# A change to a kernel

A Trainium2 kernel in Tile. Each change is traced through the code before it is run; then its result is given, and at the end why.

## The inputs

From the reference program:

~~~python
D_MODEL = 2048
BATCH = 1
SEQ = 256
DEPTH = 1
DEC_BATCH = 8
DEC_SEQ = 1
PAST_LEN = 2048
PAGE_SIZE = 128
D_MIX = D_MODEL
D_A = D_MIX // 2
D_B = D_MIX - D_A
H_A = 4
DK = D_A // H_A
DV = D_A // H_A
G_B = 8
CONV_W = 3
D_FF = 5504
CHUNK = 64
GATE_CAP = 15.0
EPS = 1e-6
D_IN_TOT = 4 * D_A + 2 * H_A + 3 * D_B
kernel_name = "hymba_mlstm_shortconv_macaron_step"
_drawn_inputs = setup_inputs
def setup_inputs(seed: int = 0) -> dict:
    key = jax.random.key(seed)
    ks = iter(jax.random.split(key, 32))
    f32 = jnp.float32
    def nrm(shape, scale):
        return jax.random.normal(next(ks), shape, f32) * scale
    def gain(shape):
        return 1.0 + nrm(shape, 0.05)
    b_in = jax.random.normal(next(ks), (DEPTH, H_A), f32) * 0.1
    b_fg = 3.0 + jax.random.normal(next(ks), (DEPTH, H_A), f32) * 0.1
    return {
        "x_prompt": nrm((BATCH, SEQ, D_MODEL), 1.0),
        "x_sample": nrm((DEC_BATCH, DEC_SEQ, D_MODEL), 1.0),
        "state_mlstm_C": nrm((DEPTH, DEC_BATCH, H_A, DK, DV), 0.1),
        "state_mlstm_n": nrm((DEPTH, DEC_BATCH, H_A, DK), 0.1),
        "state_mlstm_m": nrm((DEPTH, DEC_BATCH, H_A), 1.0),
        "state_conv": nrm((DEPTH, DEC_BATCH, CONV_W - 1, D_B), 1.0),
        "norm_ffn1": gain((DEPTH, D_MODEL)),
        "ffn1_gate": nrm((DEPTH, D_MODEL, D_FF), D_MODEL ** -0.5),
        "ffn1_up": nrm((DEPTH, D_MODEL, D_FF), D_MODEL ** -0.5),
        "ffn1_down": nrm((DEPTH, D_FF, D_MODEL), D_FF ** -0.5),
        "norm_mix": gain((DEPTH, D_MODEL)),
        "w_in": nrm((DEPTH, D_MODEL, D_IN_TOT), D_MODEL ** -0.5),
        "b_gates": jnp.concatenate([b_in, b_fg], axis=-1),
        "conv_w": nrm((DEPTH, CONV_W, D_B), CONV_W ** -0.5),
        "conv_b": nrm((DEPTH, D_B), 0.02),
        "norm_mlstm": gain((DEPTH, D_A)),
        "norm_conv": gain((DEPTH, D_B)),
        "w_out": nrm((DEPTH, D_MIX, D_MODEL), D_MIX ** -0.5),
        "norm_ffn2": gain((DEPTH, D_MODEL)),
        "ffn2_gate": nrm((DEPTH, D_MODEL, D_FF), D_MODEL ** -0.5),
        "ffn2_up": nrm((DEPTH, D_MODEL, D_FF), D_MODEL ** -0.5),
        "ffn2_down": nrm((DEPTH, D_FF, D_MODEL), D_FF ** -0.5),
        "norm_final": gain((D_MODEL,)),
    }
def setup_inputs(seed=0):
    import zlib
    import numpy as np
    out = dict(_drawn_inputs(seed))
    spreads = {}
    factors = {'conv_b': 4.82, 'norm_mlstm': 3.775, 'norm_ffn2': 3.65}
    for name, (base, spread) in spreads.items():
        noise = np.random.default_rng([zlib.crc32(name.encode()), seed]).standard_normal(out[name].shape)
        drawn = base * np.exp(spread * noise) if base else spread * noise
        out[name] = __import__('jax').numpy.asarray(drawn.astype(out[name].dtype))
    for name, factor in factors.items():
        out[name] = (out[name] * factor).astype(out[name].dtype)
    return out
~~~

## The kernel

This version passes the check below. Parts that the changes do not touch are left out, as marked.

~~~python
from contextlib import ExitStack
import concourse.bass as bass
import concourse.tile as tile
from concourse import mybir
from concourse.masks import make_identity
from concourse._compat import with_exitstack
F32 = mybir.dt.float32
F32R = mybir.dt.float32r
F16 = mybir.dt.float16
BF16 = mybir.dt.bfloat16
AF = mybir.ActivationFunctionType
ALU = mybir.AluOpType
D = 2048
KB = D // 128
SEQ = 256
NS = 8
T = SEQ + NS
DFF = 5504
NFB = DFF // 128
HALVES = (range(0, 22), range(22, NFB))
DA = 1024
NH = 4
HD = 256
EPS = 1e-6
CAP = 15.0
WK = 8
WIDE = 16
# ... lines 28 to 30 left out
SEEN = 16
SUMS = (2.0**20, 2.0**60)
SQUARES = (2.0, 2.0**29)
NSTAT = 224
SPANS = [slice(128, T), slice(0, 128)]
# ... lines 36 to 48 stand in the diff
PAIR_RATIO, TOKEN_RATIO = 2.0**6, 2.0**16
V_N1, V_MIX, V_N2, V_FIN = 0, 16, 32, 48
V_ML, V_NC, V_CB, V_CW = 64, 72, 80, 88
NV = 112
Q, K, V, O, GB, GC, XC = (8 * i for i in range(7))
# ... lines 54 to 56 left out
    return [GC + cb, XC + cb, GB + cb]
MIX_ORDER = "h0 c0 h1 c1 c2 h2 c3 c4 h3 c5 c6 c7 o0 o1 o2 o3 o4 o5 o6 o7".split()
def mix_blocks(item):
    n = int(item[1])
    return {"h": head_blocks, "c": conv_blocks, "o": lambda ob: [O + ob]}[item[0]](n)
# ... lines 62 to 76 stand in the diff
            for j in blocks:
                if sevens and j in GU_SEVEN[layer]:
                    beside((layer, "gu", j), gu[j], KB)
                elif j >= first:
                    add((layer, "g", j), gu[j, 0], KB)
                    add((layer, "u", j), gu[j, 1], KB)
            b0, b1 = blocks[0], blocks[-1] + 1
            for db in range(0, KB, 2):
                both = d[db : db + 2][:, :, b0:b1, :]
                if sevens and db // 2 in DOWN_SEVEN[layer, half]:
                    beside((layer, "dd", half, db), both, b1 - b0)
                else:
                    for i in range(2):
# ... lines 90 to 108 stand in the diff
    return plan
def hymba_step(tc: tile.TileContext, a: dict):
    nc = tc.nc
    with tc.tile_pool(name="shared", bufs=1) as pool:
        bad = pool.tile([1, 1], mybir.dt.int32, name="bad")
        ident = pool.tile([128, 128], F32, name="ident")
        beyond = pool.tile([128, SEQ], F32, name="beyond")
# ... lines 116 to 121 left out
        with tc.If(again == 0, preferred_fallthrough_block=False, label="held") as held:
            pass
        with held.Else():
            step(tc, a, shared)
@with_exitstack
def step(ctx: ExitStack, tc: tile.TileContext, a: dict, shared, bad=None):
    nc = tc.nc
    ident, beyond = shared
    PSUM = bass.MemoryType.PSUM
    half_size = bad is not None
# ... lines 132 to 138 stand in the diff
    hpool = ctx.enter_context(tc.tile_pool(name="hpool", bufs=1))
    xpool = ctx.enter_context(tc.tile_pool(name="xpool", bufs=1))
    wpool = ctx.enter_context(tc.tile_pool(name="wpool", bufs=3))
    tmp = ctx.enter_context(tc.tile_pool(name="tmp", bufs=2))
    psum = ctx.enter_context(tc.tile_pool(name="psum", bufs=4, space=PSUM))
    vecs = const.tile([128, NV], F32, name="vecs")
    h = []
    hpair, hfour = [], []
    for kb in range(0, KB, 4):
        t = hpool.tile([128, 4, T], F32, name=f"h{kb}", tag=f"h{kb}")
        hfour.append(t)
# ... lines 150 to 164 left out
    if half_size:
        for _ in range(WARM):
            idle = psum.tile([128, 512], F32, tag="ps", name="idle", bufs=8)
            nc.tensor.matmul(idle[:, :128], ones16, ones16, start=True, stop=True)
    zeros = const.tile([128, SEQ], F32, name="zeros")
    nc.vector.memset(zeros, 0.0)
    rs, eps = {}, {}
    for n, g in ((D, 1.0 / (sw * sx)), (D, 1.0), (HD, 1.0), (128, 1.0)):
        rs[n, g] = s = (g / (2.0 * n)) ** (1.0 / 3.0)
        eps[n, g] = const.tile([128, 1], F32, name=f"eps{n}_{g}")
        nc.vector.memset(eps[n, g], EPS / (s * s))
# ... lines 176 to 181 stand in the diff
        nc.gpsimd.affine_select(
            beyond, beyond, pattern=[[1, SEQ]], compare_op=ALU.is_gt, fill=0.0, base=0,
            channel_multiplier=-1,
        )
    plan = weight_plan(a, half_size)
    ready = []
    def high(dst, src, scale=1.0):
        if half_size or not isinstance(scale, float):
            nc.scalar.activation(dst, src, AF.Copy, scale=scale)
        else:
            nc.scalar.copy(dst, src)
    def low(dst, src, hi, scale=1.0):
        hi = hi if half_size else hi.bitcast(F32)
        if half_size or not isinstance(scale, float):
            nc.vector.scalar_tensor_tensor(
                dst, src, scale, hi, op0=ALU.mult, op1=ALU.subtract
            )
        else:
            nc.vector.tensor_tensor(dst, src, hi, op=ALU.subtract)
# ... lines 201 to 212 stand in the diff
            parts = wpool.tile([128, WK, 2, 128], PART, tag="w", name="w", bufs=AHEAD + 1)
            raw = raw[:, :, :m]
        if key == "four":
            n = n // several * several
            raw, parts = raw[:, :n], parts[:, :n]
            nc.sync.dma_start(raw.rearrange("p (f k) m -> p f k m", f=several), src)
            pairs = [(raw, parts[:, :, 0], parts[:, :, 1])]
        elif several > 1:
            raw, parts = raw[:, : several * n], parts[:, : several * n]
            nc.sync.dma_start(raw.rearrange("p (g k) m -> p g k m", g=several), src)
            pairs = [(raw, parts[:, :, 0], parts[:, :, 1])]
        else:
            raw, both = raw[:, :n], parts[:, :n]
            nc.sync.dma_start(raw, src)
            pairs = [(raw, both[:, :, 0, :m], both[:, :, 1, :m])]
            if half_size and key == "gates":
                pairs = [
                    (raw[:, :, 32 * g : 32 * g + 16], *(both[:, :, i, 16 * g : 16 * g + 16] for i in range(2)))
                    for g in range(2)
                ]
        lows = []
        for src, h_, l_ in pairs:
# ... lines 235 to 244 stand in the diff
                low(*x)
            ready.append(tile_)
            if tile_[0][1] in ("gu", "dd"):
                sums.append(weight_sums(parts, tile_[3]))
        held.clear()
    sums, spool, rings = [], [None], []
    def small():
        if not rings:
            raws, parts = [], []
            for g in range(2):
                t = spool[0].tile([128, 16 * TH], F32, tag=f"g{g}", name=f"raw{g}")
# ... lines 256 to 264 left out
    def weight_sums(w, n):
# ... lines 266 to 268 left out
        bc = w[:, 1 : 2 * n - 1].rearrange("p (g k) h m -> p g k h m", g=2)[:, :, 0 : 2 * m - 1 : 2]
# ... lines 270 to 276 left out
    def at(delta, fn, *args):
        agenda.setdefault(int(seq[0]) + delta, []).append((fn, args))
    def tick(step=None):
        if step is None:
            seq[0] = int(seq[0]) + 1
        else:
            seq[0] += step
        for fn, args in agenda.pop(seq[0], []):
            fn(*args)
    def bank():
        return psum.tile([128, 512], F32, tag="ps", name="ps", bufs=8)
    def three(ps, wh, wl, xk, first, last):
# ... lines 289 to 322 stand in the diff
        even, odd = (x.rearrange("p (n e) s t -> p e n s t", e=2)[:, e] for e in (0, 1))
        for n, a_, b_, op in (
            (0, odd[:, :, :, left], odd[:, :, :, right], ALU.subtract),
            (1, even[:, :, :, right], odd[:, :, :, right], ALU.subtract),
            (2, out[:, 0], even[:, :, :, right], ALU.add),
            (3, even[:, :, :, left], out[:, 2], ALU.subtract),
# ... lines 329 to 335 stand in the diff
        count, k0 = len(order), 0
        def correct(ps, w, x, first, last):
# ... lines 338 to 348 stand in the diff
            last = k0 + n == count
            for ps, hi, lo in ((one, hi0, lo0), (other, hi1, lo1)):
                for i in range(n):
                    nc.tensor.matmul(
                        ps[:, :T], hi[:, i], xs[i][:, 0], start=(k0 + i == 0), stop=False
# ... lines 354 to 360 stand in the diff
                for i in range(n // 2):
                    first = k0 + i == 0
                    end = last and i == n // 2 - 1 and f in (2, 5, 6)
                    e, o = 2 * i, 2 * i + 1
                    t = forms[k0 // 2 + i]
                    a_, b_, c_ = (hi0[:, e], lo0[:, e]), (hi0[:, o], lo0[:, o]), (hi1[:, e], lo1[:, e])
                    w = (a_, b_, c_, *((s[:, f, i, 0], s[:, f, i, 1]) for f in (1, 0, 2, 3)))[f]
                    ps, rhs, own = (
                        (one[:, left], xs[e][:, :, left], False),
                        (one[:, spare], xs[o][:, :, left], False),
                        (other[:, left], t[:, 3], False),
                        (more[:, TH : 2 * TH], t[:, 0], True),
                        (more[:, 2 * TH : 3 * TH], t[:, 1], False),
                        (more[:, left], t[:, 2], False),
                        (one[:, right], xs[e][:, :, right], False),
# ... lines 376 to 394 stand in the diff
            nc.vector.tensor_tensor(z[:, 1], other[:, :T], z[:, 1], op=ALU.subtract)
            nc.vector.tensor_reduce(
                twins[:, :, next(twin)], y[:, 1:4:2, TH - SEEN :],
                axis=mybir.AxisListType.X, op=ALU.add, apply_absolute_value=True,
            )
        return z, rest
# ... lines 401 to 410 stand in the diff
                    nc.tensor.matmul(
                        ps[32 * c : 32 * c + 32], w[:, k + c, :32],
# ... lines 413 to 458 stand in the diff
        return ps
    def products_by_span(keys, x, order, spans):
        if len(spans) == 1:
            for key in keys:
                yield key, spans[0], product(key, x, order)
            return
        held = {key: [] for key in keys}
        for _ in range(len(ready) + len(plan)):
            if not ready:
                fetch()
            tile_ = ready.pop(0)
            held[tile_[0]].append(tile_)
            fetch()
        for cols in spans:
            for key in keys:
# ... lines 474 to 480 stand in the diff
                            k == len(order) - 1,
                        )
                        k += 1
                    if n_ == 0:
                        tick(0.5)
                yield key, cols, ps
    def products4(x, ahead, squares):
        ps = [bank()[:, :T] for _ in range(4)]
        ahead(FIRST[0])
        fetch()
        for g, (k0, nk, j0, nj) in enumerate(FIRST):
            if g + 1 < len(FIRST):
                ahead(FIRST[g + 1])
# ... lines 494 to 507 stand in the diff
                        nc.tensor.matmul(
                            ps[j0 + j], w[:, nk * j + k, :], x[k0 + k][:, part, :],
                            start=(k0 + k + n == 0), stop=(k0 + k == KB - 1 and n == 2),
                        )
        return ps
    def t264(tag, bufs=2, p=128):
        return tmp.tile([p, T], F32, tag=tag, name=tag, bufs=bufs)
    def split(dst, src, scale):
        high(dst[:, 0, :], src, scale)
        low(dst[:, 1, :], src, dst[:, 0, :], scale)
# ... lines 518 to 528 left out
    def watch(ps, rows=None, scalar=False):
        if half_size:
            j, n = len(stats), ps.shape[-1]
            stats.append(j)
            for r in rows or [slice(0, 128)]:
                if scalar:
                    seen = tmp.tile([128, SEEN], F32, tag="seen", name="seen", bufs=2)
                    nc.scalar.activation(
                        seen[r], ps[r, n - SEEN : n], AF.Abs, accum_out=stat[r, j : j + 1]
                    )
                    continue
                nc.vector.tensor_reduce(
                    stat[r, j : j + 1], ps[r, n - SEEN : n], axis=mybir.AxisListType.X,
                    op=ALU.add, apply_absolute_value=True,
                )
# ... lines 544 to 551 left out
    def watch_tokens(z, j):
        sq = tmp.tile([128, 2, T], BF16, tag="yc", name="tokens", bufs=2)
        nc.scalar.activation(sq, z, AF.Square)
        def rest():
# ... lines 556 to 563 left out
    def judge_pairs(pairs):
        one, other = pairs[:, 0], pairs[:, 1]
        n = one.shape[-1]
        ok = tmp.tile([128, 3, n], F32, tag="okp", name="okp", bufs=1)
# ... lines 568 to 573 left out
        nc.vector.memset(ok[:, 2], 1.0)
        nc.vector.scalar_tensor_tensor(
            ok[:, 2, :3], squares[:, 0::2], TOKEN_RATIO, squares[:, 1::2], op0=ALU.mult,
            op1=ALU.is_ge,
        )
        nc.vector.scalar_tensor_tensor(
            ok[:, 2, 3:7], downs[:, 0], TOKEN_RATIO, downs[:, 1], op0=ALU.mult, op1=ALU.is_ge
        )
        all_ok = const.tile([128, 1], F32, name=f"verdict{len(verdicts)}")
        nc.vector.tensor_reduce(all_ok, ok, axis=mybir.AxisListType.XY, op=ALU.min)
# ... lines 584 to 590 stand in the diff
        )
        all_ok = const.tile([128, 1], F32, name=f"verdict{len(verdicts)}")
        nc.vector.tensor_reduce(all_ok, ok, axis=mybir.AxisListType.X, op=ALU.min)
        verdicts.append(all_ok)
    def rsqrt(out, ssum, n, g=1.0, later=False):
# ... lines 596 to 598 left out
        def part(tag):
            if narrow:
                return tmp.tile([128, NS], F32, tag=tag + "8", name=tag + "8", bufs=2)
# ... lines 602 to 606 left out
        def newton():
# ... lines 608 to 614 left out
            nc.vector.scalar_tensor_tensor(
                out, q[:, :w], 3.0 * n * s * s, y[:, :w], op0=ALU.add, op1=ALU.mult
# ... lines 617 to 620 left out
    def column_sums(*src):
        ps = bank()[:, : src[0].shape[-1]]
        for i, s in enumerate(src):
            nc.tensor.matmul(ps, ones, s, start=(i == 0), stop=(i == len(src) - 1))
        return ps
# ... lines 626 to 632 stand in the diff
        def cut(self, kb):
            g, i = kb // WK, kb % WK
            if i == 0:
                self.groups.append(
                    xpool.tile([128, WK, 2, T], PART, tag=f"x{g}", name=f"x{self.tag}{g}")
                )
            x = self.groups[g][:, i]
            gain = gains[:, self.col + kb : self.col + kb + 1]
            if half_size and self.col == V_N1 and kb == 0:
                nc.vector.tensor_scalar(
                    x[:, 0, :], h[0], vecs[:, self.col : self.col + 1], sx, op0=ALU.mult,
# ... lines 644 to 658 stand in the diff
            side.tensor_tensor(sq, h[kb], h[kb], op=ALU.mult)
            if new:
                self.acc = sq
            else:
                side.tensor_tensor(self.acc, self.acc, sq, op=ALU.add)
        def square_pairs(self, pool, pairs):
            for i in pairs:
                if i % 4 == 0:
                    self.four = pool.tile([128, 4, 2, T], F32, tag=f"f{i // 4}", name=f"sq{i}")
                sq = self.four[:, i % 4]
                nc.scalar.activation(sq, hpair[i], AF.Square)
# ... lines 670 to 690 left out
        def finish(self, *rest):
# ... lines 692 to 695 left out
            self.ssum = column_sums(self.acc, *rest)
            rsqrt(self.r, self.ssum, D, 1.0 / (sw * sx))
            at(2, watch_norm, self.ssum)
    def ffn(layer, norm, done, start=None, end=None):
        with ExitStack() as stack:
            apool = stack.enter_context(tc.tile_pool(name=f"act_{norm.tag}", bufs=1))
            norm.fpool = fpool = stack.enter_context(
                tc.tile_pool(name=f"forms_{norm.tag}", bufs=1)
            )
            early = {}
            sevens = GU_SEVEN[layer] if half_size else []
# ... lines 707 to 714 stand in the diff
                        [128, min(WK, len(HALVES[0]) - i), 2, T], PART, tag=f"a{g}", name=f"a{g}"
                    )
                act[j] = t = groups[g][:, i % WK]
# ... lines 718 to 724 stand in the diff
                if half_size and i in (WK - 1, 2 * WK - 1, n - 1):
                    at(2, act_form, g, groups[g][:, : min(WK, n - WK * g)])
            groups, act_forms = {}, {}
            def act_form(g, x):
                n = x.shape[1] // 2
                room = min(WK, len(HALVES[0]) - WK * g) // 2
                t = spool[0].tile([128, 4, room, 2, TH], PART, tag=f"g{g}", name=f"g{g}")[:, :, :n]
                token_sums(t, x)
                act_forms[g] = [t[:, :, i] for i in range(n)]
            def by_seven(j, i):
                z, rest = join(product_pair((layer, "gu", j), norm.x, norm.forms, range(KB)))
# ... lines 736 to 747 stand in the diff
                act = {}
                def block(i, j):
                    nonlocal first
                    pg = gate_up(j, "g")
# ... lines 752 to 757 stand in the diff
                    sg = t264("tb")
                    nc.scalar.activation(sg, zg, AF.Silu)
                    pu = gate_up(j, "u")
                    zu = t264("tc")
                    nc.vector.tensor_tensor(zu, pu, norm.r, op=ALU.mult)
# ... lines 763 to 768 stand in the diff
                    if first and start is not None:
                        ps4 = start(lambda *pairs: norm.square_pairs(fpool, pairs))
                        for n, ps in enumerate(ps4):
                            early[n // 2, "gu"[n % 2]] = ps
# ... lines 773 to 780 stand in the diff
                        continue
                    block(i, j)
                apart = 2 if half == 1 and end is not None else 0
                scale = 0.5 / (sw * sa[layer])
                def joined(half, db, z, rest):
                    rest()
                    nc.vector.scalar_tensor_tensor(
                        hpair[db // 2], z, scale, hpair[db // 2], op0=ALU.mult, op1=ALU.add
                    )
                    if half == 1:
# ... lines 791 to 794 left out
                for db in range(0, KB - apart, 2):
                    if half_size and db // 2 in DOWN_SEVEN[layer, half]:
                        forms = [x for g in range(3) for x in act_forms[g]]
                        ps = product_pair((layer, "dd", half, db), act, forms, list(blocks))
                        at(1, joined, half, db, *join(ps))
                        continue
                    for i in (db, db + 1):
                        final = half_size and i == KB - 1 and half == 1
                        if final:
                            lag[0] = False
# ... lines 805 to 811 stand in the diff
                        )
                        if half == 1:
                            done(i)
                        watch(ps, scalar=True)
                lag[0] = False
                release()
                if apart:
                    keys = [(layer, "d", half, db) for db in range(KB - apart, KB)]
                    end(keys, act, list(blocks), scale)
    n1 = Norm("1", V_N1)
    def ahead(part):
        k0, n, j0, _ = part
# ... lines 824 to 833 left out
    mix(tc, a, nm, n2, h, dict(
        const=const, tmp=tmp, psum=psum, ident=ident, ones=ones, zeros=zeros, vecs=vecs, bg=bg,
        product=product, product_beside=product_beside, products2=products2, split=split, rsqrt=rsqrt, column_sums=column_sums, t264=t264,
        bank=bank, at=at, tick=tick, queue=queue, side=side,
        beyond=beyond, half_size=half_size,
        watch=watch, high=high, low=low, PART=PART, s3=s3,
# ... lines 840 to 844 left out
    def gained(kb, cols):
        gain = vecs[:, V_FIN + kb : V_FIN + kb + 1]
# ... lines 847 to 850 left out
    def scaled(k0, n, cols, dma):
# ... lines 852 to 855 left out
    def end(keys, act, order, scale):
# ... lines 857 to 863 left out
        for key, cols, ps in products_by_span(keys, act, order, spans):
            db = key[-1]
            t = h[db][:, cols]
            nc.vector.scalar_tensor_tensor(t, ps, scale, t, op0=ALU.mult, op1=ALU.add)
            sq = t264("sq")[:, : cols.stop - cols.start]
# ... lines 869 to 879 left out
        for c in late:
            scaled(KB - 4, 4, c, nc.sync)
        newton()
    early = []
    def judge_early():
        early.append(len(stats))
        judge(stat[:, : early[0]], SUMS)
        judge(squares, SQUARES)
        judge(twins.rearrange("p g n -> p (g n)"), SUMS)
        judge_pairs(twins)
# ... lines 890 to 896 stand in the diff
            ok[:, 1], late, SUMS[1], ok[:, 0], op0=ALU.is_le, op1=ALU.mult, accum_out=count
        )
        ps = bank()[:1, :1]
        for i, v in enumerate(verdicts):
            nc.tensor.matmul(ps, v, ones[:, :1], start=(i == 0), stop=False)
        nc.tensor.matmul(ps, count, ones[:, :1], start=False, stop=True)
        return ps, 128.0 * (len(verdicts) + n) - 0.5
    if half_size:
        at(2 * NFB + 2 * KB - 4, judge_early)
# ... lines 906 to 917 left out
    for k0, n, dma in ((8, 4, nc.sync), (12, 2, nc.scalar), (14, 2, nc.sync)):
        scaled(k0, n, cols, dma)
def mix(tc, a, nm, n2, h, e):
    nc = tc.nc
    const, tmp, psum, vecs, zeros, ones = (
        e["const"], e["tmp"], e["psum"], e["vecs"], e["zeros"], e["ones"])
    ident, bg = e["ident"], e["bg"]
    product, split, rsqrt, column_sums, t264 = (
        e["product"], e["split"], e["rsqrt"], e["column_sums"], e["t264"])
    bank, at, tick, queue, side = e["bank"], e["at"], e["tick"], e["queue"], e["side"]
    watch, high, low, PART = e["watch"], e["high"], e["low"], e["PART"]
    all_k = range(KB)
    def project(b, out=None, tag="ta"):
        ps = product(("in", b), nm.x, all_k)
        z = out if out is not None else t264(tag)
        nc.vector.tensor_tensor(z, ps, nm.r, op=ALU.mult)
# ... lines 934 to 942 left out
    mp = inner.enter_context(tc.tile_pool(name="mixp", bufs=1))
# ... lines 944 to 947 left out
    if e["half_size"]:
# ... lines 949 to 956 left out
        beside = e["product_beside"]("gates", nm.x)
        parts = t264("tb")
# ... lines 959 to 974 left out
    rows = mp.tile([8, 2 * HD], F32, tag="r", name="rows")
    rows = rows[:4].rearrange("p (j t) -> p j t", j=2)
# ... lines 977 to 1042 left out
        nc.scalar.activation(em, ms, AF.Exp, scale=-1.0)
# ... lines 1044 to 1050 left out
    class Head:
        def __init__(self, hd):
# ... lines 1053 to 1089 left out
                at(5 + 1.5 * n, self.sample_update, n)
                at(6 + 1.5 * n, self.sample_terms, n)
                at(6.5 + 1.5 * n, self.sample_output, n)
            at(12.5, self.squares)
            at(13.5, self.norm)
# ... lines 1095 to 1102 stand in the diff
        def mask_log_f(self):
            self.ex = []
            for sb in range(2):
                w = SEQ - 128 * sb
                x = mp.tile([128, w], F32, tag=f"ex{sb}", name="ex", bufs=2)
                if e["half_size"]:
                    nc.gpsimd.affine_select(
                        x, self.bc[:, 0, 128 * sb :], pattern=[[1, w]], compare_op=ALU.is_gt,
# ... lines 1111 to 1188 left out
        def size(self):
            self.den = mp.tile([128, 2], F32, tag="den", name="den", bufs=2)
            for tb, po in enumerate(self.po):
                nc.scalar.activation(self.den[:, tb : tb + 1], po[:, HD : HD + 1], AF.Abs)
# ... lines 1193 to 1195 left out
        def spread(self):
            self.ss = ss = mp.tile([128, 2], F32, tag="ss", name="ss", bufs=2)
            for tb, po in enumerate(self.po):
                junk = mp.tile([128, HD], F32, tag="jkh", name="jkh")
                nc.scalar.activation(
                    junk, po[:, :HD], AF.Square, scale=self.den[:, tb : tb + 1],
                    accum_out=ss[:, tb : tb + 1],
                )
# ... lines 1204 to 1291 left out
        def sample_update(self, n):
            rb, c = self.rb[n], self.c[n]
            for b in range(2):
                col = SEQ + 2 * n + b
# ... lines 1296 to 1309 left out
        def sample_output(self, n):
            for b in range(2):
                col = SEQ + 2 * n + b
# ... lines 1313 to 1317 left out
        def squares(self):
            self.sq = mp.tile([128, 2, NS], F32, tag="sq8", name="sq8")
            nc.scalar.activation(self.sq, ha[self.hd][:, :, SEQ:T], AF.Square)
        def norm(self):
# ... lines 1322 to 1324 left out
        def scale(self):
# ... lines 1326 to 1330 left out
    class Conv:
# ... lines 1332 to 1355 left out
        def col(self, j):
# ... lines 1357 to 1376 left out
        def scale(self):
            self.newton()
            col = vecs[:, V_NC + self.cb : V_NC + self.cb + 1]
# ... lines 1380 to 1384 left out
        def low(self):
# ... lines 1386 to 1421 left out
    with tc.tile_pool(name="x3a", bufs=1, reuse_waits="tile") as x3p:
# ... lines 1423 to 1433 left out
        order = list(range(8, 16)) + list(range(8))
        for db, ps in enumerate(e["products2"]([("out", 0), ("out", 1)], x3, order)):
            result(db, ps)
        for db in range(2, KB):
# ... lines 1438 to 1465 left out
    order = list(range(8, 16)) + list(range(8))
# ... lines 1467 to 1494 left out
    got = run_bass_kernel_spmd(nc, [feed], core_ids=[0]).results[0]
# ... lines 1496 to 1511 left out
~~~

## The check

Each version is built for the chip and then run in the instruction-level simulator with its race detector on. The run must end, and the outputs must be finite and agree with the reference within bounds. A version can fail by a data race, a semaphore race, a deadlock, NaN or inf, wrong values, a read of memory that it has not written, or a refusal by the build. The simulator fills memory that was never written with NaN and refuses most reads of bytes that still belong to an earlier tile. Tile gives a tile its slot at its first write; tiles of one tag take their slots in the order in which the code first writes them, while other ready work may be reordered; a deadlock over slots is found when the kernel is built.

## Change 1, to the kernel above

~~~diff
--- before.py
+++ after.py
@@ -36,13 +36,14 @@
 BRANCHING = [getattr(mybir.EngineType, e) for e in ("SP", "Activation", "PE", "DVE")]
 FIRST = [(k, 1, 0, 4) for k in range(4)]
 FIRST += [(k, 2, j, 2) for k in range(4, KB, 2) for j in (0, 2)]
+def spread(b0, b1, n):
+    return [b0 + i for i in range(b1 - b0) if (i + 1) * n // (b1 - b0) > i * n // (b1 - b0)]
 GU_SEVEN = {
-    n: [b0 + i for b0, b1 in ((first, 21), (22, NFB - 1)) for i in range(b1 - b0) if i % 5 in (0, 2, 3)]
-    for n, first in (("1", 7), ("2", 3))
+    "1": spread(7, 21, 9) + spread(22, NFB - 1, 13), "2": spread(4, 21, 10) + spread(22, NFB - 1, 13),
 }
 DOWN_SEVEN = {
-    ("1", 0): (1, 2, 3, 5, 6, 7), ("1", 1): (1, 3, 4, 6),
-    ("2", 0): (1, 2, 3, 5, 6, 7), ("2", 1): (1, 3, 4),
+    ("1", 0): (1, 3, 4, 6, 7), ("1", 1): (1, 3, 4, 6),
+    ("2", 0): (1, 3, 4, 6, 7), ("2", 1): (1, 3, 4),
 }
 PAIRS = sum(len(v) for v in GU_SEVEN.values()) + sum(len(v) for v in DOWN_SEVEN.values())
 TH = T // 2
@@ -62,15 +63,16 @@
 def weight_plan(a, sevens):
     plan = []
     def add(key, src, n, m=128):
-        parts = -(-n // (WIDE if sevens else WK))
+        halves = sevens and key[0] in ("in", "out")
+        parts = -(-n // (WIDE if sevens and not halves else WK))
         cut = [n * i // parts for i in range(parts + 1)]
-        for k0, k1 in zip(cut, cut[1:]):
-            plan.append((key, src[:, k0:k1, :], k1 - k0, m, 1))
+        for i, (k0, k1) in enumerate(zip(cut, cut[1:])):
+            plan.append((key, src[:, k0:k1, :], k1 - k0, m, 1, i if halves else None))
     def beside(key, rows, n):
         rows = rows.rearrange("g p k m -> p g k m")
         for k0 in range(0, n, WK):
             n_ = min(WK, n - k0)
-            plan.append((key, rows[:, :, k0 : k0 + n_, :], n_, 128, 2))
+            plan.append((key, rows[:, :, k0 : k0 + n_, :], n_, 128, 2, None))
     def ffn(layer, first):
         gu, d = a[f"w{layer}gu"], a[f"w{layer}d"]
         for half, blocks in enumerate(HALVES):
@@ -90,19 +92,17 @@
                         add((layer, "d", half, db + i), both[i], b1 - b0)
     four = a["w1gu"][0:2].rearrange("j g p k m -> p (j g) k m")
     for k0, nk, j0, nj in FIRST:
-        plan.append(("four", four[:, j0 : j0 + nj, k0 : k0 + nk, :], nj * nk, 128, nj))
+        plan.append(("four", four[:, j0 : j0 + nj, k0 : k0 + nk, :], nj * nk, 128, nj, None))
     ffn("1", 2)
     add("gates", a["wg"], KB, 64)
     for item in MIX_ORDER:
         for b in mix_blocks(item):
             add(("in", b), a["win"][b], KB)
     half = KB // 2
-    if sevens:
-        beside(("two", 0), a["wout"][0:2], KB)
-    else:
-        for k0 in (0, half):
-            for db in range(2):
-                add(("out", db), a["wout"][db][:, k0 : k0 + half], half)
+    for k0 in (0, half):
+        for db in range(2):
+            src = a["wout"][db][:, k0 : k0 + half]
+            plan.append((("out", db), src, half, 128, 1, db if sevens else None))
     for db in range(2, KB):
         add(("out", db), a["wout"][db], KB)
     ffn("2", 0)
@@ -132,7 +132,7 @@
     PART = F16 if half_size else F32R
     sw, sx, s3 = (SW, SX, S3) if half_size else (1.0, 1.0, 1.0)
     sa = SA if half_size else {"1": 1.0, "2": 1.0}
-    AHEAD = 3 if half_size else 2
+    AHEAD = 6 if half_size else 2
     queue = nc.gpsimd if half_size else nc.sync
     side = nc.gpsimd if half_size else nc.vector
     const = ctx.enter_context(tc.tile_pool(name="const", bufs=1))
@@ -176,6 +176,7 @@
     gains = vecs
     if half_size:
         gains = const.tile([128, V_FIN], F32, name="gains")
+        whole = const.tile([128, V_FIN], F32, name="whole")
     if half_size:
         make_identity(nc, ident)
         nc.gpsimd.memset(beyond, 1.0)
@@ -201,12 +202,15 @@
     def fetch():
         if not plan:
             return
-        key, src, n, m, several = plan.pop(0)
+        key, src, n, m, several, sub = plan.pop(0)
         if half_size and key == "four":
             raw, parts = small()
+        elif half_size and sub == 1:
+            raw, parts = (t[:, WK:] for t in pair)
         elif half_size:
             raw = wpool.tile([128, WIDE, 128], F32, tag="wraw", name="wraw", bufs=3)
             parts = wpool.tile([128, WIDE, 2, 128], PART, tag="w", name="w", bufs=4)
+            pair[:] = raw, parts
             raw = raw[:, :, :m]
         else:
             raw = wpool.tile([128, WK, 128], F32, tag="wraw", name="wraw", bufs=AHEAD + 1)
@@ -235,10 +239,21 @@
             high(h_, src, sw)
             lows.append((l_, src, h_, sw))
         release()
-        held.append((lows, (key, parts[:, :, 0], parts[:, :, 1], n), parts))
+        held.append((lows, (key, parts[:, :, 0], parts[:, :, 1], n, size(key, sub)), parts))
         if not lag[0]:
             release()
-    held, lag = [], [False]
+    held, lag, pair = [], [False], []
+    def size(key, sub):
+        return 0 if key == "four" else 2 if half_size and sub is None else 1
+    def room():
+        if not plan:
+            return False
+        asked = sum(t[4] for t in ready) + sum(t[1][4] for t in held)
+        return asked + size(plan[0][0], plan[0][5]) <= AHEAD
+    def take(key):
+        got, hi, lo, n, _ = ready.pop(0)
+        assert got == key, (got, key)
+        return hi, lo, n
     def release():
         for lows, tile_, parts in held:
             for x in lows:
@@ -289,34 +304,46 @@
         nc.tensor.matmul(ps, wh, xk[:, 0, :], start=first, stop=False)
         nc.tensor.matmul(ps, wh, xk[:, 1, :], start=False, stop=False)
         nc.tensor.matmul(ps, wl, xk[:, 0, :], start=False, stop=last)
-    def product(key, x, order, m=128, soon=False):
+    def product_wide(key, x, order, final):
+        ps, k = bank()[:, :T], 0
+        count = len(order)
+        while k < count:
+            while room() or not ready:
+                fetch()
+            hi, lo, n = take(key)
+            if room() and not (final and k):
+                fetch()
+            if k == 0:
+                tick()
+                middle = n if n < count else n // 2
+            for i in range(n):
+                three(ps, hi[:, i], lo[:, i], x[order[k]], k == 0, k == count - 1)
+                k += 1
+                if k == middle:
+                    release()
+                    tick(0.5)
+                    middle = 0
+            release()
+        return ps
+    def product(key, x, order, m=128, final=False):
+        if half_size and key[1] in ("g", "u", "d"):
+            return product_wide(key, x, order, final)
         tick()
-        if lag[0]:
-            release()
         ps = bank()[:m, :T]
-        count, k, half = len(order), 0, 0.5
-        while k < count:
-            while plan and len(ready) + len(held) < AHEAD:
+        k, half = 0, 0.5
+        while k < len(order):
+            while room() or not ready:
                 fetch()
-            got, hi, lo, n = ready.pop(0)
-            assert got == key, (got, key)
-            one = half_size and n == count
-            if soon and k == 0:
-                fetch()
+            hi, lo, n = take(key)
             for i in range(n):
                 three(
-                    ps, hi[:, i, :m], lo[:, i, :m], x[order[k]], k == 0, k == count - 1
+                    ps, hi[:, i, :m], lo[:, i, :m], x[order[k]], k == 0, k == len(order) - 1
                 )
                 k += 1
-                if one and i == n // 2 - 1 and not soon:
-                    fetch()
-                if one and i == n // 2 - 1:
-                    tick(half)
-            if not one and not soon and (k < count or lag[0]):
+            if (k < len(order) or lag[0]) and room():
                 fetch()
-            if not one:
-                tick(half)
-                half = 0
+            tick(half)
+            half = 0
         return ps
     def token_sums(out, x):
         left, right = slice(0, TH), slice(TH, T)
@@ -329,7 +356,6 @@
         ):
             nc.vector.tensor_tensor(out[:, n], a_, b_, op=op)
     def product_pair(key, x, forms, order):
-        tick()
         one, other, more = bank(), bank(), bank()
         left, right = slice(0, TH), slice(TH, T)
         spare = slice(T, T + TH)
@@ -338,11 +364,13 @@
             nc.tensor.matmul(ps, w[0], x[:, 1], start=first, stop=False)
             nc.tensor.matmul(ps, w[1], x[:, 0], start=False, stop=last)
         while k0 < count:
-            while plan and len(ready) + len(held) < AHEAD or not ready:
+            while room() or not ready:
                 fetch()
-            got, hi, lo, n = ready.pop(0)
-            assert got == key, (got, key)
-            release()
+            hi, lo, n = take(key)
+            if room():
+                fetch()
+            if k0 in (0, WK):
+                tick()
             s = sums.pop(0)
             (hi0, lo0), (hi1, lo1) = ((hi[:, r:], lo[:, r:]) for r in (0, n))
             xs = [x[order[k0 + i]] for i in range(n)]
@@ -354,7 +382,7 @@
                     )
                 if n % 2:
                     correct(ps[:, :T], (hi[:, n - 1], lo[:, n - 1]), xs[n - 1], False, False)
-            fetch()
+            release()
             if last or k0 == 0:
                 tick(0.5)
             for f in range(7):
@@ -376,19 +404,18 @@
                     )[f]
                     correct(ps, w, rhs, first and own, end)
             k0 += n
-            if k0 == n:
-                tick()
         return one, other, more
     def join(banks):
         one, other, more = banks
-        y = tmp.tile([128, 5, TH], F32, tag="y5", name="y5", bufs=1)
+        y = spool[0].tile([128, 4, TH], F32, tag="y4", name="y4", bufs=2)
+        u = t264("ta")[:, :TH]
         p = more[:, : 3 * TH].rearrange("p (n t) -> p n t", n=3)
         z = y[:, 0:4].rearrange("p (g s) t -> p g (s t)", g=2)
         nc.scalar.copy(y[:, 0], one[:, T : T + TH])
         def rest():
-            nc.vector.tensor_tensor(y[:, 4], y[:, 0], p[:, 0], op=ALU.subtract)
+            nc.vector.tensor_tensor(u, y[:, 0], p[:, 0], op=ALU.subtract)
             nc.vector.tensor_tensor(
-                y[:, 1:3], p[:, 1:3], y[:, 4].unsqueeze(1).to_broadcast([128, 2, TH]), op=ALU.add
+                y[:, 1:3], p[:, 1:3], u.unsqueeze(1).to_broadcast([128, 2, TH]), op=ALU.add
             )
             nc.vector.tensor_tensor(y[:, 3], p[:, 1], y[:, 2], op=ALU.add)
             nc.vector.tensor_tensor(z[:, 0], one[:, :T], z[:, 0], op=ALU.add)
@@ -401,10 +428,9 @@
     def product_beside(key, x):
         tick()
         ps = bank()[:, :T]
-        while plan and len(ready) + len(held) < AHEAD:
+        while room() or not ready:
             fetch()
-        got, hi, lo, n = ready.pop(0)
-        assert got == key and n == KB, (got, key, n)
+        hi, lo, n = take(key)
         for k in range(0, n, 4):
             for term, (w, part) in enumerate(((hi, 0), (hi, 1), (lo, 0))):
                 for c in range(4):
@@ -413,46 +439,25 @@
                         x[k + c][:, part, :], start=(k + term == 0),
                         stop=(k + 4 == KB and term == 2), tile_position=(0, 32 * c),
                     )
-            if k == KB // 2 - 4:
+            if k == KB // 2 - 4 and room():
                 fetch()
         return ps
-    def products_two(x, order):
-        ps = [bank()[:, :T] for _ in range(2)]
-        for k0 in range(0, KB, WK):
-            tick()
-            while plan and len(ready) + len(held) < AHEAD:
-                fetch()
-            got, hi, lo, n = ready.pop(0)
-            assert got == ("two", 0) and n == WK, got
-            for j in range(2):
-                for i in range(n):
-                    k = k0 + i
-                    three(
-                        ps[j], hi[:, WK * j + i], lo[:, WK * j + i], x[order[k]], k == 0,
-                        k == KB - 1,
-                    )
-                if j == 0:
-                    fetch()
-                    tick(0.5)
-        return ps
     def products2(keys, x, order):
-        if half_size:
-            return products_two(x, order)
         ps = [bank()[:, :T] for _ in keys]
         k = 0
         while k < len(order):
             tick()
             for j, key in enumerate(keys):
-                while plan and len(ready) + len(held) < AHEAD:
+                while room() or not ready:
                     fetch()
-                got, hi, lo, n = ready.pop(0)
-                assert got == key, (got, key)
+                hi, lo, n = take(key)
                 for i in range(n):
                     three(
                         ps[j], hi[:, i, :], lo[:, i, :], x[order[k + i]], k + i == 0,
                         k + i == len(order) - 1,
                     )
-                fetch()
+                if room():
+                    fetch()
                 if j == 0:
                     tick(0.5)
             k += n
@@ -474,7 +479,7 @@
                 tick()
                 ps = bank()[:, : cols.stop - cols.start]
                 k = 0
-                for n_, (_, hi, lo, n) in enumerate(held[key]):
+                for n_, (_, hi, lo, n, _) in enumerate(held[key]):
                     for i in range(n):
                         three(
                             ps, hi[:, i, :], lo[:, i, :], x[order[k]][:, :, cols], k == 0,
@@ -494,14 +499,14 @@
                 fetch()
             else:
                 more = range(0, KB // 2, 2)
-                while len(ready) < AHEAD + 1:
+                while room():
                     fetch()
                     if more:
                         squares(more[0], more[0] + 1)
                         more = more[1:]
                 for i in more:
                     squares(i, i + 1)
-            _, hi, lo, _ = ready.pop(0)
+            hi, lo, _ = take("four")
             for n, (w, part) in enumerate(((hi, 0), (hi, 1), (lo, 0))):
                 for k in range(nk):
                     for j in range(nj):
@@ -584,7 +589,7 @@
         verdicts.append(all_ok)
     def judge(x, bounds):
         n = x.shape[-1]
-        ok = tmp.tile([128, 5 * TH], F32, tag="y5", name="ok", bufs=1)[:, :n]
+        ok = tmp.tile([128, 2 * SEQ], F32, tag="wide", name="ok", bufs=1)[:, :n]
         nc.vector.tensor_scalar(ok, x, bounds[0], None, op0=ALU.is_ge)
         nc.vector.scalar_tensor_tensor(
             ok, x, bounds[1], ok, op0=ALU.is_le, op1=ALU.mult
@@ -626,7 +631,7 @@
     class Norm:
         def __init__(self, tag, col):
             self.tag, self.col, self.x, self.acc = tag, col, [None] * KB, None
-            self.forms, self.groups = [], []
+            self.forms, self.groups, self.scaled = [], [], False
         def block(self, kb):
             self.cut(kb)
             self.square(kb)
@@ -644,15 +649,32 @@
                     op1=ALU.mult,
                 )
                 nc.vector.tensor_scalar_mul(gains, vecs[:, :V_FIN], sx)
+                nc.vector.tensor_scalar_mul(whole, vecs[:, :V_FIN], sx * sw * sx)
                 low(x[:, 1, :], h[0], x[:, 0, :], gain)
             else:
                 split(x, h[kb], gain)
             self.x[kb] = x
             return x
         def form(self, g):
-            t = self.fpool.tile([128, 4, 4, 2, TH], PART, tag=f"f{g}", name=f"f{g}")
+            t = xpool.tile([128, 4, 4, 2, TH], PART, tag=f"x{g}", name=f"f{g}")
             token_sums(t, self.groups[g])
             self.forms += [t[:, :, i] for i in range(4)]
+        def renew(self, *blocks):
+            for kb in blocks:
+                g, i = kb // WK, kb % WK
+                if kb == 0:
+                    self.new = []
+                if i == 0:
+                    self.new.append(
+                        self.fpool.tile([128, WK, 2, T], PART, tag=f"f{g}", name=f"r{g}")
+                    )
+                t, x = t264("sq"), self.new[g][:, i]
+                gain = whole[:, self.col + kb : self.col + kb + 1]
+                nc.vector.scalar_tensor_tensor(t, h[kb], gain, self.r, op0=ALU.mult, op1=ALU.mult)
+                split(x, t, 1.0)
+        def swap(self):
+            self.groups, self.scaled = self.new, True
+            self.x = [t[:, i] for t in self.new for i in range(WK)]
         def square(self, kb):
             new = self.acc is None
             sq = t264("acc", 1) if new else t264("sq")
@@ -707,8 +729,14 @@
             def gate_up(j, which):
                 return early.pop((j, which), None) or product((layer, which, j), norm.x, range(KB))
             first = True
-            def activated(j, i, zu, sg):
-                nc.vector.tensor_tensor(zu, zu, sg, op=ALU.mult)
+            unit = 1.0 / (sw * sx)
+            def activated(j, i, zu, sg, src=None):
+                if src is None:
+                    nc.vector.tensor_tensor(zu, zu, sg, op=ALU.mult)
+                else:
+                    nc.vector.scalar_tensor_tensor(
+                        zu, src, unit, sg, op0=ALU.mult, op1=ALU.mult
+                    )
                 g = i // WK
                 if i % WK == 0:
                     groups[g] = apool.tile(
@@ -718,7 +746,7 @@
                 high(t[:, 0, :], zu, sa[layer])
                 rest = t[:, 1, :], zu, t[:, 0, :], sa[layer]
                 if lag[0] and j < blocks[-1] - 2:
-                    at(0.5 if j in sevens and j + 1 in sevens else 1.5, low, *rest)
+                    at(1.5, low, *rest)
                 else:
                     low(*rest)
                 n = len(blocks) // 2 * 2
@@ -736,12 +764,9 @@
                 sg = t264("tb")
                 def halves():
                     rest()
-                    nc.vector.tensor_tensor(
-                        z, z, norm.r.unsqueeze(1).to_broadcast([128, 2, T]), op=ALU.mult
-                    )
-                    nc.scalar.activation(sg, z[:, 0], AF.Silu)
+                    nc.scalar.activation(sg, z[:, 0], AF.Silu, scale=unit)
                 at(1, halves)
-                at(2, activated, j, i, z[:, 1], sg)
+                at(2, activated, j, i, z[:, 1], sg, z[:, 1])
             if half_size:
                 spool[0] = stack.enter_context(tc.tile_pool(name=f"seven_{norm.tag}", bufs=1))
             for half, blocks in enumerate(HALVES):
@@ -752,6 +777,14 @@
                     if first:
                         norm.finish()
                         first = False
+                    if norm.scaled:
+                        sg = t264("tb")
+                        nc.scalar.activation(sg, pg, AF.Silu, scale=unit)
+                        watch(pg, scalar=True)
+                        pu = gate_up(j, "u")
+                        activated(j, i, t264("tc"), sg, pu)
+                        watch(pu, scalar=True)
+                        return
                     zg = t264("ta")
                     nc.vector.tensor_tensor(zg, pg, norm.r, op=ALU.mult)
                     watch(pg, scalar=True)
@@ -763,6 +796,8 @@
                     activated(j, i, zu, sg)
                     watch(pu, scalar=True)
                 for i, j in enumerate(blocks):
+                    if half_size and j == (5 if start is not None else 3):
+                        norm.swap()
                     if j in sevens:
                         by_seven(j, i)
                         continue
@@ -773,8 +808,10 @@
                         for which in "gu":
                             early[2, which] = product((layer, which, 2), norm.x, range(KB))
                     if half_size and j == (3 if start is not None else 1):
+                        for n in range(WK):
+                            at(1 + n / 2, norm.renew, 2 * n, 2 * n + 1)
                         for g in range(2):
-                            at((4 + 2 * g) if start is not None else (1 + g), norm.form, g)
+                            at(6 + g + (start is not None), norm.form, g)
                     lag[0] = half_size and j >= (3 if start is not None else 1)
                     if (j, "g") in early and not first:
                         at(j / 2 + 1, block, i, j)
@@ -805,7 +842,7 @@
                             release()
                         ps = product(
                             (layer, "d", half, i), act, list(blocks),
-                            soon=final,
+                            final=final,
                         )
                         nc.vector.scalar_tensor_tensor(
                             h[i], ps, scale, h[i], op0=ALU.mult, op1=ALU.add
@@ -890,7 +927,7 @@
     def judge_late():
         late = stat[:, early[0] : len(stats)]
         n = len(stats) - early[0]
-        ok = tmp.tile([128, 2, NSTAT], F32, tag="y5", name="ok", bufs=1)[:, :, :n]
+        ok = tmp.tile([128, 2, NSTAT], F32, tag="wide", name="ok", bufs=1)[:, :, :n]
         nc.vector.tensor_scalar(ok[:, 0], late, SUMS[0], None, op0=ALU.is_ge)
         count = const.tile([128, 1], F32, name="count")
         nc.vector.scalar_tensor_tensor(
@@ -1095,8 +1132,7 @@
             at(14.5, self.scale)
         def load_decays(self):
             if e["half_size"]:
-                bc = tmp.tile([128, 5 * TH], F32, tag="y5", name="bc", bufs=1)
-                self.bc = bc[:, : 2 * SEQ].rearrange("p (j t) -> p j t", j=2)
+                self.bc = tmp.tile([128, 2, SEQ], F32, tag="wide", name="bc", bufs=1)
             else:
                 self.bc = mp.tile([128, 2, SEQ], F32, tag="bc", name="bc", bufs=1)
             queue.dma_start(self.bc, drows[self.hd].partition_broadcast(128))
~~~

### Trace

1. The diff, hunk by hunk.
- `spread`, `GU_SEVEN`, `DOWN_SEVEN`: which blocks go in pairs. `PAIRS` changes.
- `weight_plan`: a sixth field `sub`; "in"/"out" weights come as halves; key "two" goes.
- `AHEAD = 6`; a `whole` tile in const, 48 F32 = 192 B.
- `fetch`: sub 1 fills `t[:, WK:]` of the tile in `pair`. New `size`, `room`, `take`.
- `product_wide` for g/u/d; `product`, `product_pair`, `product_beside`, `products2` use `room`.
- `join`: `y4` in `spool[0]`, 4*132*4*2 = 4224 B; `u` from tag "ta".
- `judge`, `judge_late`, `load_decays`: tag "wide", 2048 B, for "y5", 2640 B.
- Norm: `form` goes into xpool tag `x{g}`; `renew` and `swap` are new; `renew` writes fpool tag `f{g}`.
- ffn: `unit`, scaled activations, new `at` times.

2. Block lists. `spread(7, 21, 9)`: i=0 gives 9//14 = 0, no; i=1 gives 18//14 = 1, so block 8 is first. `spread(4, 21, 10)`: first is block 5. `spread(22, 42, 13)`: i=0 no, i=1 gives 26//20 = 1, block 23; i=19 yes, block 41. Blocks 21 and 42 stay single. The pairs number 22+23+17 = 62, and `PAIRS` is computed from the same lists. The plan and the loops both use these lists.

3. Plan against consumption. "in" has 16 blocks of k, so `parts` = 2, cut 0, 8, 16, subs 0 and 1. "out" 0/1 gives (0,k0), (1,k0), (0,8), (1,8) with subs 0,1,0,1; `products2` takes them in that order. "gates" has `key[0]` = "g", so one tile of 16 with sub None. "d" with 22 is 11+11, with 21 is 10+11. Each `take` asserts its key, and none is met out of order. Sub 1 always follows its sub 0 directly, so `pair` holds the right tile, and its slices 8:16 do not overlap those of sub 0.

4. Can tag "w" with 4 slots deadlock? Wide: the current tile plus at most three asked tiles (6 units) is 4. Halves, with A.0 taken: A.1, B, C, D.0 make 6 units, and A.0 and A.1 share one slot, so A, B, C, D is 4. The raw tag has 3 slots, and `fetch` calls `release()` before it holds the next, so only one low is pending. `products_by_span` gathers 4 tiles, exactly 4 slots. The bound holds.

5. Can `while room() or not ready: fetch()` spin? It would need an empty plan with `ready` empty. `held` keeps a tile back only while `lag[0]` is set, and the end sets `lag[0] = False` and `release()`. With a plan left, `fetch` itself releases the held tile. No trip spins.

6. Ticks in layer 1. At j=3, seq is s. Blocks 1 and 2 were deferred to s+1.5 and s+2. `renew` is set for s+1 to s+4.5. j=3 runs s+1 to s+2.5; j=4 runs s+3 to s+4.5, since `product_wide` ticks at k=0 and at middle=8. All eight pieces are issued before `norm.swap()` at j=5. Deferred blocks 1 and 2 run with `scaled` False, and their banks come from unscaled x. `norm.r` is written in block 0.

7. `form` at s+7 and s+8 falls in j=6 (s+7 to s+8.5); the first pair is 8. It reads `self.groups[g]`, by then the renewed groups. Layer 2: j=1 sets `renew`, j=2 ends at s+4.5, swap at j=3, form at s+6 and s+7, first pair j=5 from s+9. The forms exist before use.

8. Does `form` overwrite live x? The old x0 was last read by products before the swap, all earlier in the code, so the slot wait covers them. Sizes: 4*4*2*132 = 4224 elements, 8*2*264 = 4224. In fpool, the squares `[128, 4, 2, T]` F32 are 8448 B and the renewed group in F16 is 8448 B; the squares' sum precedes `renew`.

9. Scale. `whole` = gain*sx*sw*sx, `r` carries 1/(sw*sx), so t = gain*sx*h*rstd. The product is sw*sx times the true one, and `unit` removes this in Silu and in the `up` factor exactly once. `whole` is written at kb 0 of `n1`, and column 32+kb < 48. Within an ffn h changes only in the down phase, after `renew`. The operands of the new `scalar_tensor_tensor` are SBUF, or one PSUM input, on VectorE; both are legal.

10. `y4` life. Pair j ends at s+2.5; `halves` at s+3, `activated` at s+4, the deferred `low` at s+5.5. The tile of j+1 is written after s+4.5, that of j+2 after s+6.5. Two slots suffice. `u` is first written in `rest` and read there at once.

11. `act_form` against acts. For i=21 in half 0, T+2 falls in the second down product, and the first down pair is db=2, whose `forms` list is built after it. In half 1, block 41 is activated at T+2 and its form comes at T+4; down products 0 and 1 tick T+3 and T+4. Both are in time. Lows at +1.5 precede forms at +2.

12. `product_pair` now calls `release()` before the seven-form matmuls read `s`. `weight_sums` may then ask for a fourth sums tile while `s` is still unread. Its slot count is in left-out lines. If it has three slots, that write waits for this trip's matmuls, which need only `s`, the weight parts, xs, forms and the banks `one`, `other` and `more`. `more` needs a bank: three of the previous pair plus three is 6 of 8, and `rest` ran at the first tick. The wait is not a cycle, if these are ordinary tiles.

13. Banks at the pair boundary: `rest` reads the previous banks while the next pair writes others; TensorE and VectorE stay in different banks, which the Trainium skill (PSUM) requires.

14. Space. In ffn the growth is about 4224+192-592, or about 3,800 B. The total depends on left-out tiles and cannot be formed. In the mix the sum shrinks.

15. `judge` holds at most 512 columns: stats up to 224, twins 124. `judge_late` needs 2*224 = 448. `judge_early` at 114 ticks: pairs still make two ticks, so the schedule is as before, after the last pair at db=8. The fallback path keeps one unit per tile, the "four" tiles apart, with AHEAD 2 and 3 slots.

16. Weighing. No printed line yields a fault. The riskiest new access is `form` writing xpool `x{g}` over the old x; `norm.swap()` before it and the slot wait close it. What remains is the unseen space total and the sums' slots. The forecast is a pass.

Verdict before the run: it passes the check (chance of passing: 75 in 100).

### Result

The version passed the check. It also gave the right result on a Trainium2 chip.

## Why change 1 passed

A near version read memory that it had not written, or went out of bounds:

~~~text
RuntimeError: Attempt to read data for sbuf tensor twins_176 (id: 27) accessed memory that's partially uninitialized
~~~

From that version to this one:

~~~diff
--- before.py
+++ after.py
@@ -316,10 +316,12 @@
             if k == 0:
                 tick()
+                middle = n if n < count else n // 2
             for i in range(n):
                 three(ps, hi[:, i], lo[:, i], x[order[k]], k == 0, k == count - 1)
                 k += 1
-                if k == (n if n < count else n // 2):
+                if k == middle:
                     release()
                     tick(0.5)
+                    middle = 0
             release()
         return ps
~~~

The likeliest break was the tick count in `product_wide`. `judge_early` runs at a fixed count, `2 * NFB + 2 * KB - 4` = 114 whole ticks, and reads all of `twins`.

With 21 blocks, the second half's "d" weights come as tiles of 10 and 11. The near version compared `k` with the current tile's `n`. It ticked 0.5 at k = 10 (n = 10) and again at k = 11 (n = 11), so one product used two whole counts.

Counted from that `at`, layer 2 enters its second down phase at 86 + 16 = 102. In this version blocks 0 and 1 take 103 and 104, pair 2 takes 105–106, blocks 4 and 5 take 107–108, pair 6 takes 109–110 and pair 8 takes 111–112. Pair 8's `joined` runs at 113, before 114.

In the near version blocks 0, 1, 4 and 5 each cost one more, so 114 is pair 6's second tick. The columns of pairs 6 and 8 are unwritten. That matches the message: "twins_176 ... partially uninitialized".

`middle`, fixed at k = 0 and cleared by `middle = 0`, allows one half tick. The rule comes from the code; the message shows the unwritten read.

The trace in hindsight. Step 15 decided it: it put `judge_early` at 114, after the pair at db=8, which the recount confirms. But its reason, "pairs still make two ticks", covers only pairs. Step 3 had "with 21 is 10+11", yet no step ran `product_wide` through those two tiles; step 6 ran only middle=8. So the line that mattered was never tested.

Steps 12 and 14 rested on left-out lines, the sums' slot count and the space total; the pass settles that the build accepts both.

To carry over. When a rewritten loop advances a counter that schedules other work, count its ticks for every tile split, unequal ones such as 10+11 included, up to the last fixed-count reader.
